# Rework of the per-chunk masked score block in the RWKV prep stage: PSUM placement of the 64x64 head products and the masked copy back into X

A Trainium2 kernel in Tile, reviewed for correctness before it was run.

## The reference

~~~python
import jax, jax.numpy as jnp
from jax import lax
import numpy as np
D_MODEL = 1024
BATCH = 1
SEQ = 512
DEPTH = 2
DEC_BATCH = 1
DEC_SEQ = 32
PAST_LEN = 512
CHUNK = 64
N_MEM = 256
MEM_HEADS = 4
MEM_HEAD_DIM = D_MODEL // MEM_HEADS
D_FF = 2816
LRU_WIDTH = D_MODEL // 2
LRU_BLOCKS = 8
LRU_BLOCK = LRU_WIDTH // LRU_BLOCKS
CONV_WIDTH = 4
LRU_C = 8.0
RET_HEADS = 4
RET_WIDTH = D_MODEL // 2
RET_HEAD_DIM = RET_WIDTH // RET_HEADS
ROPE_BASE = 10000.0
L0_IN = 2 * LRU_WIDTH + 4 * RET_WIDTH
RWKV_HEAD = 64
RWKV_HEADS = D_MODEL // RWKV_HEAD
LORA_W = 64
LORA_A = 64
LORA_G = 128
LN_EPS = 1e-5
RWKV_GN_EPS = 64e-5
ALPHA = (2 * DEPTH) ** 0.25
BETA = (8 * DEPTH) ** -0.25
kernel_name = "hybrid_streaming_encoder_step"
def layer_norm(x, g, b, eps=LN_EPS):
    xf = x.astype(jnp.float32)
    mu = xf.mean(-1, keepdims=True)
    var = jnp.square(xf - mu).mean(-1, keepdims=True)
    return ((xf - mu) * lax.rsqrt(var + eps) * g + b).astype(x.dtype)
def post_norm(x, sub, g, b):
    return layer_norm(ALPHA * x + sub, g, b)
def swiglu(x, w_up, w_down):
    gate, up = jnp.split(x @ w_up, 2, axis=-1)
    return (jax.nn.silu(gate) * up) @ w_down
def causal_conv(x, buf, w, b):
    T = x.shape[1]
    xpad = jnp.concatenate([buf.astype(x.dtype), x], axis=1)
    y = b + sum(xpad[:, j:j + T] * w[j] for j in range(CONV_WIDTH))
    return y, xpad[:, T:]
def rg_lru(x, h0, w_a, b_a, w_x, b_x, lam):
    B, T, _ = x.shape
    xb = x.reshape(B, T, LRU_BLOCKS, LRU_BLOCK)
    r = jax.nn.sigmoid(jnp.einsum('btgi,gij->btgj', xb, w_a).reshape(B, T, LRU_WIDTH) + b_a)
    i = jax.nn.sigmoid(jnp.einsum('btgi,gij->btgj', xb, w_x).reshape(B, T, LRU_WIDTH) + b_x)
    log_a = -LRU_C * jax.nn.softplus(-lam.astype(jnp.float32)) * r.astype(jnp.float32)
    a = jnp.exp(log_a)
    u = jnp.sqrt(-jnp.expm1(2.0 * log_a)) * (i * x).astype(jnp.float32)
    u = u.at[:, 0].add(a[:, 0] * h0.astype(jnp.float32))
    def combine(c1, c2):
        a1, b1 = c1
        a2, b2 = c2
        return a1 * a2, a2 * b1 + b2
    _, h = lax.associative_scan(combine, (a, u), axis=1)
    return h.astype(x.dtype), h[:, -1].astype(h0.dtype)
def rotary(x, pos):
    half = x.shape[-1] // 2
    inv_freq = ROPE_BASE ** (-jnp.arange(half, dtype=jnp.float32) / half)
    ang = pos.astype(jnp.float32)[:, None] * inv_freq[None, :]
    cos = jnp.cos(ang)[None, :, None, :]
    sin = jnp.sin(ang)[None, :, None, :]
    xf = x.astype(jnp.float32)
    x1, x2 = xf[..., :half], xf[..., half:]
    return jnp.concatenate([x1 * cos - x2 * sin, x1 * sin + x2 * cos], axis=-1)
def retention(q, k, v, s0, chunk):
    B, T, H, dk = q.shape
    dv = v.shape[-1]
    n = T // chunk
    log_g = jnp.log1p(-(2.0 ** (-5.0 - jnp.arange(H, dtype=jnp.float32))))
    qc = q.astype(jnp.float32).reshape(B, n, chunk, H, dk)
    kc = (k.astype(jnp.float32) * dk ** -0.5).reshape(B, n, chunk, H, dk)
    vc = v.astype(jnp.float32).reshape(B, n, chunk, H, dv)
    idx = jnp.arange(chunk, dtype=jnp.float32)
    diff = idx[:, None] - idx[None, :]
    dmask = jnp.where(diff >= 0, jnp.exp(log_g[:, None, None] * jnp.maximum(diff, 0.0)), 0.0)
    scores = jnp.einsum('bnihd,bnjhd->bnhij', qc, kc) * dmask
    inner = jnp.einsum('bnhij,bnjhv->bnihv', scores, vc)
    zeta = jnp.exp(log_g[:, None] * (chunk - 1.0 - idx)[None, :])
    kv_chunk = jnp.einsum('bnjhd,hj,bnjhv->bnhdv', kc, zeta, vc)
    chunk_decay = jnp.exp(log_g * chunk)[None, :, None, None]
    def step(S, kv):
        return chunk_decay * S + kv, S
    s_last, s_prev = lax.scan(step, s0.astype(jnp.float32), jnp.moveaxis(kv_chunk, 1, 0))
    s_prev = jnp.moveaxis(s_prev, 0, 1)
    xi = jnp.exp(log_g[None, :] * (idx[:, None] + 1.0))[:, :, None]
    cross = jnp.einsum('bnihd,bnhdv->bnihv', qc, s_prev) * xi
    return (inner + cross).reshape(B, T, H, dv), s_last
def mixer_ab(x, pos, conv_buf, h0, s0, w_in, conv_w, conv_b, lru_wa, lru_ba, lru_wx, lru_bx,
             lru_lambda, ret_gn_g, ret_gn_b, w_out):
    B, T, _ = x.shape
    xa, ga, q, k, v, g = jnp.split(x @ w_in, 6, axis=-1)
    xc, new_buf = causal_conv(xa, conv_buf, conv_w, conv_b)
    h, h_last = rg_lru(xc, h0, lru_wa, lru_ba, lru_wx, lru_bx, lru_lambda)
    ya = h * jax.nn.gelu(ga)
    q = rotary(q.reshape(B, T, RET_HEADS, RET_HEAD_DIM), pos)
    k = rotary(k.reshape(B, T, RET_HEADS, RET_HEAD_DIM), pos)
    v = v.reshape(B, T, RET_HEADS, RET_HEAD_DIM)
    o, s_last = retention(q, k, v, s0, min(CHUNK, T))
    o = layer_norm(o, ret_gn_g.reshape(RET_HEADS, RET_HEAD_DIM), ret_gn_b.reshape(RET_HEADS, RET_HEAD_DIM))
    yb = o.reshape(B, T, RET_WIDTH).astype(x.dtype) * jax.nn.silu(g)
    y = jnp.concatenate([ya, yb], axis=-1) @ w_out
    return y, (new_buf, h_last, s_last.astype(s0.dtype))
def mixer_c(x, shift_buf, s0, mu, w_rkv, w0, w1, w2, a0, a1, a2, g1, g2, k_k, k_a, r_k,
            gn_g, gn_b, w_out):
    B, T, D = x.shape
    f32 = jnp.float32
    x_prev = jnp.concatenate([shift_buf.astype(x.dtype), x[:, :-1]], axis=1)
    xm = x[None] + (x_prev - x)[None] * mu[:, None, None, :]
    rkv = jnp.einsum('pbtd,pde->pbte', xm[:3], w_rkv)
    r, k, v = rkv[0], rkv[1], rkv[2]
    w = -jax.nn.softplus(-(w0 + jnp.tanh(xm[3] @ w1) @ w2)) - 0.5
    decay = jnp.exp(-jnp.exp(w.astype(f32)))
    iclr = jax.nn.sigmoid(a0 + (xm[4] @ a1) @ a2)
    g = jax.nn.sigmoid(xm[5] @ g1) @ g2
    hs = lambda t: t.reshape(B, T, RWKV_HEADS, RWKV_HEAD).astype(f32)
    r, k, v, decay, iclr = hs(r), hs(k), hs(v), hs(decay), hs(iclr)
    kk = k * k_k.reshape(RWKV_HEADS, RWKV_HEAD)
    kk = kk / jnp.maximum(jnp.linalg.norm(kk, axis=-1, keepdims=True), 1e-12)
    k = k * (1.0 + (iclr - 1.0) * k_a.reshape(RWKV_HEADS, RWKV_HEAD))
    def step(S, inp):
        r_t, w_t, k_t, v_t, kk_t, b_t = inp
        sa = jnp.einsum('bhvk,bhk->bhv', S, -kk_t)
        S = S * w_t[:, :, None, :] + sa[..., None] * b_t[:, :, None, :] + v_t[..., None] * k_t[:, :, None, :]
        return S, jnp.einsum('bhvk,bhk->bhv', S, r_t)
    tm = lambda t: jnp.moveaxis(t, 1, 0)
    s_last, o = lax.scan(step, s0.astype(f32), (tm(r), tm(decay), tm(k), tm(v), tm(kk), tm(kk * iclr)))
    o = jnp.moveaxis(o, 0, 1)
    o = layer_norm(o, gn_g.reshape(RWKV_HEADS, RWKV_HEAD), gn_b.reshape(RWKV_HEADS, RWKV_HEAD), RWKV_GN_EPS)
    o = o + (r * k * r_k).sum(-1, keepdims=True) * v
    y = (o.reshape(B, T, D).astype(x.dtype) * g) @ w_out
    return y, (x[:, -1:].astype(shift_buf.dtype), s_last.astype(s0.dtype))
def cross_attn(x, mem_k, mem_v, w_q, w_o):
    B, T, D = x.shape
    q = (x @ w_q).reshape(B, T, MEM_HEADS, MEM_HEAD_DIM)
    s = jnp.einsum('bthd,bmhd->bhtm', q, mem_k).astype(jnp.float32) * MEM_HEAD_DIM ** -0.5
    p = jax.nn.softmax(s, axis=-1).astype(x.dtype)
    o = jnp.einsum('bhtm,bmhd->bthd', p, mem_v).reshape(B, T, D)
    return o @ w_o
def run_trunk(x, pos, mem_k, mem_v, states, ln_g, ln_b, ffn_up, ffn_down, xa_q, xa_o, mixer_params):
    new_states = []
    for layer in range(DEPTH):
        x = post_norm(x, 0.5 * swiglu(x, ffn_up[layer, 0], ffn_down[layer, 0]), ln_g[layer, 0], ln_b[layer, 0])
        if layer % 2 == 0:
            y, st = mixer_ab(x, pos, *states[layer], *mixer_params[layer])
        else:
            y, st = mixer_c(x, *states[layer], *mixer_params[layer])
        x = post_norm(x, y, ln_g[layer, 1], ln_b[layer, 1])
        x = post_norm(x, cross_attn(x, mem_k[layer], mem_v[layer], xa_q[layer], xa_o[layer]),
                      ln_g[layer, 2], ln_b[layer, 2])
        x = post_norm(x, 0.5 * swiglu(x, ffn_up[layer, 1], ffn_down[layer, 1]), ln_g[layer, 3], ln_b[layer, 3])
        new_states.append(st)
    return x, new_states
def setup_inputs(seed: int = 0) -> dict:
    key = jax.random.key(seed)
    ks = iter(jax.random.split(key, 64))
    f32 = jnp.float32
    def nrm(shape, scale):
        return scale * jax.random.normal(next(ks), shape, f32)
    def uni(shape, lo, hi):
        return jax.random.uniform(next(ks), shape, f32, minval=lo, maxval=hi)
    D = D_MODEL
    lam_p = uni((LRU_WIDTH,), 0.9, 0.999)
    return {
        'x_prompt': nrm((BATCH, SEQ, D), 1.0),
        'x_sample': nrm((DEC_BATCH, DEC_SEQ, D), 1.0),
        'mem_prompt': nrm((BATCH, N_MEM, D), 1.0),
        'state_conv0': nrm((DEC_BATCH, CONV_WIDTH - 1, LRU_WIDTH), 1.0),
        'state_lru0': nrm((DEC_BATCH, LRU_WIDTH), 0.5),
        'state_ret0': nrm((DEC_BATCH, RET_HEADS, RET_HEAD_DIM, RET_HEAD_DIM), 0.5),
        'state_shift1': nrm((DEC_BATCH, 1, D), 1.0),
        'state_wkv1': nrm((DEC_BATCH, RWKV_HEADS, RWKV_HEAD, RWKV_HEAD), 0.5),
        'cache_mem_k': nrm((DEPTH, DEC_BATCH, N_MEM, MEM_HEADS, MEM_HEAD_DIM), 1.0),
        'cache_mem_v': nrm((DEPTH, DEC_BATCH, N_MEM, MEM_HEADS, MEM_HEAD_DIM), 1.0),
        'ln_g': 1.0 + nrm((DEPTH, 4, D), 0.02),
        'ln_b': nrm((DEPTH, 4, D), 0.02),
        'ffn_up': nrm((DEPTH, 2, D, 2 * D_FF), D ** -0.5),
        'ffn_down': nrm((DEPTH, 2, D_FF, D), BETA * D_FF ** -0.5),
        'xa_q': nrm((DEPTH, D, D), D ** -0.5),
        'xa_k': nrm((DEPTH, D, D), D ** -0.5),
        'xa_v': nrm((DEPTH, D, D), D ** -0.5),
        'xa_o': nrm((DEPTH, D, D), BETA * D ** -0.5),
        'l0_w_in': nrm((D, L0_IN), D ** -0.5),
        'l0_conv_w': nrm((CONV_WIDTH, LRU_WIDTH), CONV_WIDTH ** -0.5),
        'l0_conv_b': nrm((LRU_WIDTH,), 0.01),
        'l0_lru_wa': nrm((LRU_BLOCKS, LRU_BLOCK, LRU_BLOCK), LRU_BLOCK ** -0.5),
        'l0_lru_ba': nrm((LRU_WIDTH,), 0.01),
        'l0_lru_wx': nrm((LRU_BLOCKS, LRU_BLOCK, LRU_BLOCK), LRU_BLOCK ** -0.5),
        'l0_lru_bx': nrm((LRU_WIDTH,), 0.01),
        'l0_lru_lambda': jnp.log(lam_p) - jnp.log1p(-lam_p),
        'l0_ret_gn_g': 1.0 + nrm((RET_WIDTH,), 0.02),
        'l0_ret_gn_b': nrm((RET_WIDTH,), 0.02),
        'l0_w_out': nrm((LRU_WIDTH + RET_WIDTH, D), BETA * (LRU_WIDTH + RET_WIDTH) ** -0.5),
        'l1_mu': uni((6, D), 0.0, 1.0),
        'l1_w_rkv': nrm((3, D, D), D ** -0.5),
        'l1_w0': uni((D,), -6.5, -1.5),
        'l1_w1': nrm((D, LORA_W), D ** -0.5),
        'l1_w2': nrm((LORA_W, D), 0.1 * LORA_W ** -0.5),
        'l1_a0': nrm((D,), 0.1),
        'l1_a1': nrm((D, LORA_A), D ** -0.5),
        'l1_a2': nrm((LORA_A, D), 0.1 * LORA_A ** -0.5),
        'l1_g1': nrm((D, LORA_G), D ** -0.5),
        'l1_g2': nrm((LORA_G, D), LORA_G ** -0.5),
        'l1_k_k': 0.85 + nrm((D,), 0.05),
        'l1_k_a': 1.0 + nrm((D,), 0.05),
        'l1_r_k': nrm((RWKV_HEADS, RWKV_HEAD), 0.1),
        'l1_gn_g': 1.0 + nrm((D,), 0.02),
        'l1_gn_b': nrm((D,), 0.02),
        'l1_w_out': nrm((D, D), BETA * D ** -0.5),
    }
def reference(x_prompt, x_sample, mem_prompt, state_conv0, state_lru0, state_ret0, state_shift1, state_wkv1,
              cache_mem_k, cache_mem_v, ln_g, ln_b, ffn_up, ffn_down, xa_q, xa_k, xa_v, xa_o,
              l0_w_in, l0_conv_w, l0_conv_b, l0_lru_wa, l0_lru_ba, l0_lru_wx, l0_lru_bx, l0_lru_lambda,
              l0_ret_gn_g, l0_ret_gn_b, l0_w_out, l1_mu, l1_w_rkv, l1_w0, l1_w1, l1_w2, l1_a0, l1_a1, l1_a2,
              l1_g1, l1_g2, l1_k_k, l1_k_a, l1_r_k, l1_gn_g, l1_gn_b, l1_w_out):
    params_ab = (l0_w_in, l0_conv_w, l0_conv_b, l0_lru_wa, l0_lru_ba, l0_lru_wx, l0_lru_bx, l0_lru_lambda,
                 l0_ret_gn_g, l0_ret_gn_b, l0_w_out)
    params_c = (l1_mu, l1_w_rkv, l1_w0, l1_w1, l1_w2, l1_a0, l1_a1, l1_a2, l1_g1, l1_g2, l1_k_k, l1_k_a,
                l1_r_k, l1_gn_g, l1_gn_b, l1_w_out)
    mixer_params = (params_ab, params_c)
    Bp, Tp, _ = x_prompt.shape
    dt = x_prompt.dtype
    pos_p = jnp.arange(Tp, dtype=jnp.int32)
    mem_k_p = jnp.einsum('bmd,lde->lbme', mem_prompt, xa_k).reshape(DEPTH, Bp, N_MEM, MEM_HEADS, MEM_HEAD_DIM)
    mem_v_p = jnp.einsum('bmd,lde->lbme', mem_prompt, xa_v).reshape(DEPTH, Bp, N_MEM, MEM_HEADS, MEM_HEAD_DIM)
    zero_states = ((jnp.zeros((Bp, CONV_WIDTH - 1, LRU_WIDTH), dt), jnp.zeros((Bp, LRU_WIDTH), dt),
                    jnp.zeros((Bp, RET_HEADS, RET_HEAD_DIM, RET_HEAD_DIM), dt)),
                   (jnp.zeros((Bp, 1, D_MODEL), dt), jnp.zeros((Bp, RWKV_HEADS, RWKV_HEAD, RWKV_HEAD), dt)))
    y_prompt, st_p = run_trunk(x_prompt, pos_p, mem_k_p, mem_v_p, zero_states, ln_g, ln_b, ffn_up, ffn_down,
                               xa_q, xa_o, mixer_params)
    Ts = x_sample.shape[1]
    pos_s = PAST_LEN + jnp.arange(Ts, dtype=jnp.int32)
    sample_states = ((state_conv0, state_lru0, state_ret0), (state_shift1, state_wkv1))
    y_sample, st_s = run_trunk(x_sample, pos_s, cache_mem_k, cache_mem_v, sample_states, ln_g, ln_b, ffn_up,
                               ffn_down, xa_q, xa_o, mixer_params)
    (p_conv0, p_lru0, p_ret0), (p_shift1, p_wkv1) = st_p
    (s_conv0, s_lru0, s_ret0), (s_shift1, s_wkv1) = st_s
    return (y_prompt, y_sample, mem_k_p, mem_v_p, p_conv0, p_lru0, p_ret0, p_shift1, p_wkv1,
            s_conv0, s_lru0, s_ret0, s_shift1, s_wkv1)
_drawn_inputs = setup_inputs
def setup_inputs(seed=0):
    import zlib
    import numpy as np
    out = dict(_drawn_inputs(seed))
    spreads = {}
    factors = {'l0_lru_ba': 8.0,
     'l0_lru_bx': 8.0,
     'l0_ret_gn_g': 8.0,
     'l0_ret_gn_b': 8.0,
     'l1_w1': 8.0,
     'l1_w2': 8.0,
     'l1_gn_g': 8.0,
     'l1_gn_b': 8.0}
    for name, (base, spread) in spreads.items():
        noise = np.random.default_rng([zlib.crc32(name.encode()), seed]).standard_normal(out[name].shape)
        drawn = base * np.exp(spread * noise) if base else spread * noise
        out[name] = __import__('jax').numpy.asarray(drawn.astype(out[name].dtype))
    for name, factor in factors.items():
        out[name] = (out[name] * factor).astype(out[name].dtype)
    return out
~~~

## The kernel before

This version failed with a data race:

~~~text
PsumBankConflict: PSUM bank conflict (core 0): PE WRITE(mm1_64) and the earlier PE WRITE(mm1_64) both use PSUM bank 1, partitions 0-31, and nothing orders them: the earlier instruction is PE instruction #13836 and engine PE is only synchronized with PE instructions through #13765. PSUM collision: two Tensor Engine matmuls from different row tiles (stationary operands at SBUF partitions 0 and 64, tiling mode 64x64) write the same PSUM bank quadrant (partitions 0-63 and 0-63) without ordering. The PE array runs different row tiles of one tiling mode concurrently; on trn2 this is NRT error 1004 (PSUM_COLLISION) at 4 or more fp32 columns per matmul and silently wrong sums at 1-2 columns. Order the two with a semaphore wait, or put them on different banks. (neuron-cc's scheduler fences such pairs, in a pass concourse does not run; Tile serializes the accesses to each PSUM bank.)
Prior Instruction I-17826 :  PE Matmult out=[dt.float32@mm1_64_set:[[512, 64], [1, 64]]] in=[dt.float32@XHA_108_17549_set:[[2048, 64], [1, 64]], dt.float32@W2_110_17551_set:[[2048, 64], [1, 64]]] start_tensor_calc=True stop_tensor_calc=True tile_size=(64, 64) tile_position=(0, 0) 
Current Instruction I-17827 :  PE Matmult out=[dt.float32@mm1_64_set+64:[[512, 64], [1, 64]]] in=[dt.float32@XHA_108_17549_set+131072:[[2048, 64], [1, 64]], dt.float32@W2_110_17551_set+131072:[[2048, 64], [1, 64]]] start_tensor_calc=True stop_tensor_calc=True tile_size=(64, 64) tile_position=(64, 0) 
~~~

Parts that the change does not touch are left out, as marked.

~~~python
import math
from bisect import bisect_right, insort
from contextlib import contextmanager
import numpy as np
import concourse.bass as bass
import concourse.tile as tile
from concourse import mybir
from concourse.hw_specs import get_activation_tables
F32 = mybir.dt.float32
F32R = mybir.dt.float32r
I32 = mybir.dt.int32
AF = mybir.ActivationFunctionType
ALU = mybir.AluOpType
PSUM = bass.MemoryType.PSUM
DRAM = bass.MemoryType.DRAM
D = 1024
NC_ = 8
FF = 2816
NA, NB = 256, 288
NT = NA + NB
ALPHA = 4.0 ** 0.25
EPS = 1e-5
GN_EPS = 64e-5
NSLOT = 5
NRAW = 3
WORK = (4096, 3552)
BAND = 1000000
HOLD = 0.0
PE = 42
PF = 68
LA = 8
LB = 4
SOLO = [("mix1", PE, "xa1", PF)]
LEAD = {"mix0": LA, "ffn01": LB, "mix1": 24}
AHEAD = 4
GSP = 300.0
GE = 300.0
GL = -1.0
GM = -200.0
PUSH = 8
TT = 1
FIN = 1
LN2 = 1
MEM_FILL = 28
LOG_G = np.log1p(-(2.0 ** (-5.0 - np.arange(4, dtype=np.float32)))).astype(np.float32)
DEC = math.exp(-0.5)
def const_arrays():
# ... lines 48 to 79 left out
    m[:64] = m[64:]
    c["wmask"] = m
    r, k = np.arange(32)[:, None], np.arange(32)[None, :]
    same = lambda n: r // n == k // n
    inv = np.stack([-1 * ((k > r) & same(8)), -1 * ((k < r) & same(8)), (k > r) & same(16) & ~same(8), (k > r) & ~same(16), r == k],
                   1).astype(np.float32)
    c["winv"] = np.tile(inv, (4, 1, 1))
# ... lines 87 to 142 left out
class Clock:
# ... lines 144 to 149 left out
    def area(self, ap):
        t = ap.tensor
        if ap.space == DRAM:
            q, f = slice(0, 1), slice(0, 1)
            size = 1
        else:
            (ps, pn), rest = ap.ap[0], ap.ap[1:]
            p0, f0 = divmod(ap.offset, ps)
            size = ps // 32 + 1
            q = slice(p0 // 32, (p0 + pn - 1) // 32 + 1)
            f = slice(f0 // 32, (f0 + sum((n - 1) * st for st, n in rest)) // 32 + 1)
        c = self.cells.get(t.name)
        if c is None:
# ... lines 163 to 315 left out
TABLES = {AF.Silu: ("silu",), AF.Gelu_apprx_tanh: ("gelu",), AF.Tanh: ("gelu", "silu", "exp"), AF.Exp: ("ln", "exp"),
          AF.Ln: ("ln",), AF.Sqrt: ("sqrt",)}
class Kern(Clock):
# ... lines 319 to 325 left out
    def plan(self, eng, dur, outs, ins, queue=None):
        s = self.op(eng, dur, outs, [t for t in ins if t is not None and not isinstance(t, (int, float))], self.band, queue)
        self.tc.cur_priority = 10000000 + int(s) + self.band * (BAND if self.band > 0 else 0000)
    def mm(self, out, lhsT, rhs, start=True, stop=True, side=1):
        n = free_size(rhs)
        m = out.shape[0]
        if lhsT.dtype == F32R:
            cost = n / 2.4 + 13 if n >= 256 else max(4 * n / 2.4, m / 1.2) + 2
        elif m > 64 and side == 1:
            cost = max(4 * n / 2.4, 2 * m / 1.2) + 15
        else:
            cost = (4 * n / 2.4 + 2 * m / 1.2) / side + 2
        self.plan("pe", cost, [out], [lhsT, rhs])
        self.nc.tensor.matmul(out, lhsT, rhs, start=start, stop=stop)
# ... lines 340 to 476 left out
    def setup_weights(self):
        self.slots = Res(self, [self.wslot(k) for k in range(NSLOT)])
        self.raws = Res(self, [self.pool.tile([128, 8, 128], F32, name="wr%d" % k) for k in range(NRAW)])
# ... lines 480 to 566 left out
    def slot(self, tag, shape, dt=F32):
        self.uid += 1
        t = self.pool.tile(shape, dt, tag=tag, name="%s_%d" % (tag, self.uid))
# ... lines 570 to 575 left out
def bc(ap, shape):
    return ap.to_broadcast(shape)
def build(tc, ins, outs, consts, stages=None):
    nc = tc.nc
    K = Kern(tc, ins, outs, consts, stages)
    with tc.tile_pool(name="sb", bufs=1) as pool, tc.tile_pool(name="ps", bufs=1, space=PSUM) as psp, \
            tc.tile_pool(name="dr", bufs=1, space=DRAM) as drp:
        K.pool, K.psp, K.drp = pool, psp, drp
        K.mmb = Res(K, [psp.tile([128, 512], F32, name="mm%d" % k) for k in range(4)])
        K.aux = Res(K, [psp.tile([128, 512], F32, name="ax%d" % k) for k in range(4)])
        K.setup_weights()
        K.ar = Arenas([Arena(pool.tile([128, n], F32, name="arena%d" % k), n) for k, n in enumerate(WORK)])
# ... lines 588 to 590 left out
VEC = {}
def load_params(K):
    nc, i = K.nc, K.i
    yield event(K, "x", "B")
    K.bones = K.pool.tile([128, 128], F32, name="bonest")
    K.dma(K.bones, K.c["bones"])
    K.cent = K.pool.tile([128, 128], F32, name="centt")
# ... lines 598 to 613 left out
    K.pv = K.pool.tile([128, tot], F32, name="pv")
    col = 0
    for g in groups:
        blk = yield from K.ar.take((128,))
        st, = blk
        r = 0
        for n, ap, k in g:
            K.dma(st[r:r + k], ap)
            VEC[n] = col + r
            r += k
        ps = yield from K.aux.take()
        K.tr(ps[:, :r], st[:r])
        K.vcopy(K.pv[:, col:col + r], ps[:, :r])
        K.aux.give(ps)
        blk.free()
        col += r
    K.lng2 = K.pool.tile([128, 64], F32, name="lng2")
    K.ts(K.lng2, K.pv[:, VEC["ln_g"]:VEC["ln_g"] + 64], -0.5)
    K.gng2 = K.pool.tile([128, 8], F32, name="gng2")
# ... lines 633 to 636 left out
def setup_consts(K):
    nc, pool, c = K.nc, K.pool, K.c
    K.ident = pool.tile([128, 128], F32, name="identt")
    K.dma(K.ident, c["ident"])
    K.ones = pool.tile([128, 128], F32, name="onest")
    K.memset(K.ones, 1.0 / D)
    K.eps = pool.tile([128, 4], F32, name="epst")
    K.memset(K.eps[:, 0:1], EPS)
    K.memset(K.eps[:, 1:2], 64 * GN_EPS)
def program(K):
    setup_consts(K)
    A, B = Half("A", NA, 0), Half("B", NB, NA)
# ... lines 649 to 687 left out
    K.ov = K.pool.tile([128, 48], F32, name="ov")
# ... lines 689 to 728 left out
PIECES = [(0, 8), (8, 15), (15, 22)]
W_IN = [k * 4 + j for j in range(4) for k in (1, 0, 5, 2, 3, 4)]
# ... lines 731 to 758 left out
def load_x(K, h):
# ... lines 760 to 772 left out
    for src, t0, m, st in parts:
        for q in range(2):
            ps = yield from K.aux.take()
            p3 = ps.rearrange("p (a b) -> p a b", a=4)
            for c in range(4):
                K.tr(p3[:, c, :m], st[:m, (q * 4 + c) * 128:(q * 4 + c) * 128 + 128])
            d = (slice(None), slice(q * 4, q * 4 + 4), slice(t0, t0 + m))
            K.act(h.xh[d], p3[:, :, :m])
            K.tt(h.xl[d], p3[:, :, :m], h.xh[d].bitcast(F32), ALU.subtract)
# ... lines 782 to 912 left out
def post_ln(K, h, l, e, whole=False, final=False):
    n, x = h.n, h.x
    col = (l * 4 + e) * 8
    yield K.params
    K.task[7] = -1
# ... lines 918 to 926 left out
    rsqrt2(K, q, t, cm, 0)
    gb = lambda c: (K.lng2[:, col + c:col + c + 1], vec(K, "ln_b", col + c))
    def first(c):
        K.tt(x[:, c], x[:, c], pm, ALU.subtract)
# ... lines 931 to 961 left out
def mem_kv(K):
# ... lines 963 to 976 left out
    K.kt = [K.drp.tile([1024, 256], F32, name="kt%d" % l) for l in range(2)]
    K.vt = [K.drp.tile([256, 1024], F32, name="vt%d" % l) for l in range(2)]
# ... lines 979 to 1147 left out
def setup_mix0(K):
# ... lines 1149 to 1167 left out
    K.tail = K.pool.tile([128, 4, 3], F32, name="tail")
    K.hlast = K.pool.tile([128, 4], F32, name="hlast")
    hb = K.pool.tile([128, 8], F32, name="hb")
# ... lines 1171 to 1175 left out
    q = K.pool.tile([128, 6, 4], F32, name="spl")
# ... lines 1177 to 1192 left out
    K.c8 = K.pool.tile([128, 4], F32, name="c8")
# ... lines 1194 to 1323 left out
def retain(K, h, hd, qb, kb, vb, sil, hh, hl):
# ... lines 1325 to 1343 left out
    for ci, (t0, L) in enumerate(chunks):
        zero = not isb and ci == 0
        S = s2 if L == 32 else K.ret[:, hd]
# ... lines 1347 to 1355 left out
        yield K.done()
        p2 = yield from K.aux.take()
        K.mm(p2[:L, 0:128], m[:L, :L], vt[:L], stop=zero)
        if not zero:
            K.mm(p2[:L, 0:128], qx[:, t0:t0 + L], S, start=False)
        K.mm(p2[:, 128:256], kt[:L], vt[:L])
        K.act(o[:L, ci], p2[:L, 0:128])
        if zero:
            K.vcopy(S, p2[:, 128:256])
        else:
            K.stt(S, S, float(np.exp(LOG_G[hd].astype(np.float64) * L)), p2[:, 128:256], ALU.mult, ALU.add)
        K.aux.give(p2)
        K.bn(st[:L, 18 + ci * 2:20 + ci * 2], st[:L, ci * 6:ci * 6 + 6], o[:L, ci])
        yield K.done()
# ... lines 1370 to 1392 left out
def setup_mix1(K):
# ... lines 1394 to 1398 left out
    K.winv = lc[:, 2560:2720].rearrange("p (k t) -> p k t", k=5)
    K.wmask, K.sgn = lc[:, 2816:2880], lc[:, 2880:2881]
    K.dma(K.w2a2[0:64], i["l1_w2"])
    K.dma(K.w2a2[64:128], i["l1_a2"])
    K.dma(K.g2, i["l1_g2"])
    K.gmemset(K.smask, 1.0)
    K.gmemset(K.smask[:, ::32], 0.0)
    K.dma(K.wmask, c["wmask"])
    K.dma(K.winv, c["winv"])
    K.dma(K.sgn, c["sgn"])
    K.xlast = K.pool.tile([128, 8], F32, name="xlast")
    event(K, "lc1").fire(K)
def lora_weights(K, h):
# ... lines 1412 to 1420 left out
    for t, u, nm, p in ((g1, gm, "l1_g1", 5), (wa[:, :, 0:64], wm[:, :, 0:64], "l1_w1", 3),
                        (wa[:, :, 64:128], wm[:, :, 64:128], "l1_a1", 4)):
        yield K.ready([t])
        K.dma(t, K.i[nm].rearrange("(c p) m -> p c m", p=128))
        K.gtt(u, t, vec(K, "mu", p * 8, 8)[:, :, None].to_broadcast(list(t.shape)))
    event(K, "l1w", h.name).fire(K)
def mixer1(K, h):
# ... lines 1428 to 1465 left out
        for c in range(8):
            xm = blk.aps[0][:, c % 2]
            K.stt(xm, dx[:, c], mu(p, c), x[:, c], ALU.mult, ALU.add)
            split(K, h.xh[:, c], h.xl[:, c], xm, c)
            if c == 1:
                t1 = K.done()
        blk.free()
        yield t1
        dst[p] = K.slot({2: "V", 1: "HL", 0: "HH"}[p] + h.name, [128, 8, n])
        for j in range(8):
            ps = yield from K.linear(h, h.xh, h.xl)
            K.act(dst[p][:, j], ps[:, :n])
            K.mmb.give(ps)
            yield
    h.r, h.k, h.v = dst[0], dst[1], dst[2]
    event(K, "proj", h.name).fire(K)
    if not isb:
        K.spawn(wkv(K), 0)
    yield event(K, "wkv", h.name)
    unlimit(h.solo)
    if not isb:
        give_kv(K, "VA")
    yield K.done()
    yh = K.slot("HH" + h.name, [128, 8, n], F32R)
    yl = K.slot("XL" + h.name, [128, 8, n], F32R)
    for c in range(8):
        split(K, yh[:, c], yl[:, c], h.k[:, c], c)
    for j in range(8):
        ps = yield from K.linear(h, yh, yl)
        yield from out_piece(K, h, j, ps)
        yield
    h.xh = K.slot("XH" + h.name, [128, 8, n], F32R)
    h.xl = K.slot("XL" + h.name, [128, 8, n], F32R)
def wkv_norm(K, w):
    for b, (h, t0, L) in enumerate(w.blk):
        yield event(K, "chain", b)
        F = 8 * L
        o = h.k[:, :, t0:t0 + L]
        v, q = (w.nb[:, k:k + F].rearrange("p (a b) -> p a b", a=8) for k in (0, 512))
        bv = lambda t: t[:, :, None].to_broadcast([128, 8, L])
        yield K.done()
        ps = yield from w.pl.take()
        p3 = ps[:, :F].rearrange("p (a b) -> p a b", a=8)
        K.mm(p3, K.cent, o)
        K.act(v, p3, AF.Square)
        yield K.done()
        pv = yield from w.pb.take()
        p4 = pv[:, :F].rearrange("p (a b) -> p a b", a=8)
        K.mm(p4, K.bones, v)
        rsqrt2(K, q, p4, v, 1)
        w.pb.give(pv)
        K.tt(o, p3, q)
        w.pl.give(ps)
        K.tt(o, o, bv(K.gng2))
        K.tt(o, o, h.r[:, :, t0:t0 + L], ALU.add)
        K.tt(o, o, bv(vec(K, "gn_b", 0, 8)), ALU.add)
        yield
        ps = yield from w.pl.take()
        for j in range(8):
            K.mm(ps[:, j * L:j * L + L], K.g2[:, j * 128:j * 128 + 128], h.tg[:, t0:t0 + L])
        K.tt(o, o, ps[:, :F].rearrange("p (a b) -> p a b", a=8))
        w.pl.give(ps)
        if b in (3, 8):
            event(K, "wkv", h.name).fire(K)
        yield
def wkv(K):
    nc = K.nc
    A, B = K.A, K.B
    w = K.w = type("W", (), {})()
    slots, raws = yield from K.lend(3, 1)
    tags = ["W%d" % t[2] for t in slots]
    w.units = Res(K, [])
    for t in ("XHA", "XLA"):
        units(K, w, t, 2048)
    kl = K.slot(tags[0], [128, 2, 2, 8, 64])
    w.kls = Res(K, [kl[:, 0], kl[:, 1]])
    kt = K.slot(tags[1], [128, 2, 16, 64])
    w.kt = [kt[:, 0], kt[:, 1]]
    for t in w.kt:
        K.vcopy(t[0:64], K.ident[0:64, None, 0:64].to_broadcast([64, 16, 64]))
    K.qt.give("Q1", "P0")
    tb = K.slot(tags[2], [128, 2048])
    w.z = [tb[:, k:k + 256] for k in range(0, 1536, 256)]
    nt = K.slot("P1", [128, 1152])
    w.z2 = [nt[:, 0:512], nt[:, 512:1024]]
    w.tb = [tb[:, 1536:1792], tb[:, 1792:2048], None]
    w.y = [K.slot("Q0", [128, 16, 64]), raws[0].rearrange("p a (b v) -> p (a b) v", v=64)]
    w.blk = [(A, 64 * b, 64) for b in range(4)] + [(B, 64 * b, 64) for b in range(4)] + [(B, 256, 32)]
    w.pc = Res(K, [K.pool.tile([64, 8, 2], F32, name="pc%d" % k) for k in range(6)])
    w.chunks = [(b, c) for b, (h, t0, L) in enumerate(w.blk) for c in range(L // 32)]
    w.ck, w.kl, w.gone = {}, {}, ()
    ar = K.ar.parts[0]
    top = yield from ar.top(2816)
    nb = yield from K.ar2.take((1280,))
    w.nb, w.tb[2] = nb.aps[0][:, :1024], nb.aps[0][:, 1024:]
    w.a = [ar.t[:, top + 512 * k:top + 512 * k + 512] for k in range(5)]
    w.rs = ar.t[:, top + 2560:top + 2816].rearrange("p (g v) -> p g v", g=4)
    a3 = yield from K.aux.take(3)
    m2 = yield from K.mmb.take(2)
    w.cb, w.pl, w.pb = a3[:2], Res(K, a3[2:]), Res(K, m2)
    w.ps = w.pb
    evs = [K.spawn(f(K, w), 0, p)
           for f, p in ((wkv_prep, -1), (wkv_solve, -2), (wkv_load, -3), (wkv_chain, -4), (wkv_norm, -1))]
    for e in evs:
        yield e
    ar._put(top)
    nb.free()
    K.qt.give("Q0", "P1")
    give_kv(K, "VB")
    K.aux.give(*a3)
    K.mmb.give(*m2)
    K.raws.give(*raws)
    K.slots.give(*[K.wslot(t[2]) for t in slots])
def units(K, w, tag, size):
    t = K.slot(tag, [128, size])
    w.units.give((tag, t[:, 0:2048].rearrange("p (c h t) -> p c h t", c=2, h=16)))
def wkv_turn(K, w):
    w.gone = ("XHA", "XLA")
    w.units.free = [u for u in w.units.free if u[2][0] not in w.gone]
    for t in ("XHB", "XLB"):
        units(K, w, t, 2304)
def wkv_prep(K, w):
    nc = K.nc
    for b, (h, t0, L) in enumerate(w.blk):
        nch = L // 32
        yield event(K, "proj", h.name)
        F = 8 * L
        r, k, v = (t[:, :, t0:t0 + L] for t in (h.r, h.k, h.v))
        a1, a2, a3, a4, a5 = (t[:, :F].rearrange("p (a b) -> p a b", a=8) for t in w.a)
        flat = lambda t: t.rearrange("p a b -> p (a b)")
        vb = lambda nm: vec(K, nm, 0, 8)[:, :, None].to_broadcast([128, 8, L])
        K.tt(a4, k, vb("k_k"))
        K.act(a5, a4, AF.Square)
        pn = yield from w.pb.take()
        K.mm(pn[:, :F], K.bones, flat(a5))
        K.ts(flat(a5), pn[:, :F], 1e-24, op0=ALU.max)
        w.pb.give(pn)
        rsqrt2(K, a3, a5, a1)
        K.stt(a4, a4, -0.5, a3, ALU.mult, ALU.mult)
        for q, t, nm in ((0, a1, "w0"), (64, a3, "a0")):
            ps = yield from w.pb.take()
            for j in range(8):
                K.mm(ps[:, j * L:j * L + L], K.w2a2[q:q + 64, j * 128:j * 128 + 128], h.tw[q:q + 64, t0:t0 + L])
            K.tt(t, ps[:, :F].rearrange("p (a b) -> p a b", a=8), vb(nm), ALU.add)
            w.pb.give(ps)
            K.act(t, t, AF.Exp, scale=-1.0)
            K.act(t, t, AF.Ln, bias=1.0)
            K.act(t, t, AF.Exp, scale=-1.0)
        yield
        K.scan(flat(a2), K.smask[:, :F], flat(a1), 0.0)
        K.act(a1, a2, AF.Exp, scale=-DEC)
        K.act(a2, a2, AF.Exp, scale=DEC)
        ic, P, Pv, kk = a3, a1, a2, a4
        K.stt(a5, ic, -1.0, vb("k_a"), ALU.add, ALU.mult)
        K.stt(k, a5, 1.0, k, ALU.add, ALU.mult)
        K.tt(a3, kk, ic)
        yield
        if b == 4:
            wkv_turn(K, w)
        tx, X = yield from w.units.take()
        KL = w.kl[b] = yield from w.kls.take()
        by = lambda t: t.rearrange("p j (c t) -> p c j t", t=32)
        kb = KL[:, :nch].rearrange("p c j (s t) -> p s c j t", s=2)
        xv = X[:, :nch].rearrange("p c (j e) (s t) -> p e s c j t", e=2, s=2)
        K.tt(kb[:, 0], by(k), by(Pv))
        K.tt(kb[:, 1], by(a3), by(Pv))
        K.tt(xv[:, 0, 0], by(r), by(P))
        K.tt(xv[:, 0, 1, :, :, 1:32], by(kk)[:, :, :, 1:32], by(P)[:, :, :, 0:31])
        K.vcopy(xv[:, 0, 1, :, :, 0], by(kk)[:, :, :, 0])
        yield
        yield lambda: b == 0 or event(K, "cut", b - 1).set
        n = 128 * nch
        cut = lambda t: t[:, :n].rearrange("p (g t) -> p g t", t=32)
        mk = lambda i: K.winv[:, i:i + 1].to_broadcast([128, 4 * nch, 32])
        ps = yield from w.pb.take()
        up, lo = cut(ps[:, :256]), cut(ps[:, 256:])
        for out, x, y in ((up, KL, X), (lo, X, KL)):
            for c in range(nch):
                for hd in range(16):
                    j, e = divmod(hd, 2)
                    g, q = divmod(hd, 4)
                    u = slice(64 * e, 64 * e + 64)
                    x1, y1 = (t[u, c, j if t is KL else 2 * j, 32:64] for t in (x, y))
                    K.mm(out[32 * q:32 * q + 32, 4 * c + g], x1, y1, side=4)
        et, ft, d, dt = (cut(w.z[i]) for i in range(4))
        K.tt(dt, up, mk(0))
        K.tt(d, lo, mk(1))
        K.tt(et, up, mk(2))
        K.tt(ft, up, mk(3))
        w.pb.give(ps)
        event(K, "kb", b).fire(K)
        yield
        for c in range(nch):
            PC = yield from w.pc.take()
            w.ck[b, c] = (X[:, c], KL[:, c], PC, tx, X)
            for e in range(2):
                K.vcopy(PC[:, :, e], P[64 * e:64 * e + 64, :, 32 * c + 31])
            ps = yield from w.pb.take()
            for j in range(8):
                for e in range(2):
                    p, col = 64 * (j % 2), ((j // 2) * 2 + e) * 64
                    u = slice(64 * e, 64 * e + 64)
                    K.mm(ps[p:p + 64, col:col + 64], KL[u, c, j], X[u, c, 2 * j], side=4)
            x2 = X[:, c].rearrange("p (j e) t -> p e j t", e=2)
            K.act(x2[0:64, 1], x2[64:128, 0])
            x4 = X[:, c].rearrange("p (a p2 e) t -> p p2 a e t", p2=2, e=2)
            for p in range(2):
                u = slice(64 * p, 64 * p + 64)
                K.tt(x4[64:128, p], ps[u].rearrange("p (a e t) -> p a e t", a=4, e=2),
                     K.wmask[u, None, None, :].to_broadcast([64, 4, 2, 64]))
            w.pb.give(ps)
            event(K, "kl", b, c).fire(K)
            yield
        K.tt(a2, r, k)
        K.tt(a2, a2, vb("r_k"))
        pn = yield from w.pb.take()
        K.mm(pn[:, :F], K.bones, flat(a2))
        K.tt(r, pn[:, :F].rearrange("p (a b) -> p a b", a=8), v)
        w.pb.give(pn)
def wkv_solve(K, w):
    nc = K.nc
    for b, (h, t0, L) in enumerate(w.blk):
        nch = L // 32
        n = 128 * nch
        yield event(K, "kb", b)
        yield lambda: b < 3 or event(K, "chain", b - 3).set
        view = lambda t: t.rearrange("p (g t) -> p g t", t=32)
        cut = lambda t: view(t[:, :n])
        m = lambda k: K.winv[:, k:k + 1].to_broadcast([128, 4 * nch, 32])
        et, ft, d, dt, idt, id2, gt, id4, iw, iw2 = (cut(w.z[k]) for k in (0, 1, 2, 3, 4, 5, 2, 3, 5, 2))
        d2, t8, t16 = (w.z2[k].rearrange("p (s n) -> p s n", s=2)[:, :, :n].rearrange("p s (g t) -> p s g t", t=32)
                       for k in (0, 1, 0))
        def product(out, left, right):
            for g in range(4 * nch):
                for q in range(4):
                    u = slice(32 * q, 32 * q + 32)
                    K.mm(out[u, g], left[u, g], right[u, g], side=4)
        def bank():
            ps = yield from w.ps.take()
            return ps, cut(ps[:, :256]), cut(ps[:, 256:])
        K.tt(idt, dt, m(4), ALU.add)
        yield
        ps, p, pt = yield from bank()
        product(p, dt, d)
        product(pt, d, dt)
        both = ps.rearrange("p (s n) -> p s n", s=2)[:, :, :n].rearrange("p s (g t) -> p s g t", t=32)
        K.act(d2, both)
        K.tt(id2, p, m(4), ALU.add)
        w.ps.give(ps)
        yield
        ps, p, pt = yield from bank()
        product(p, d2[:, 1], d2[:, 0])
        product(pt, id2, idt)
        K.tt(id4, p, m(4), ALU.add)
        K.act(gt, pt)
        w.ps.give(ps)
        yield
        ps, p, pt = yield from bank()
        product(p, gt, id4)
        product(pt, id4, gt)
        both = ps.rearrange("p (s n) -> p s n", s=2)[:, :, :n].rearrange("p s (g t) -> p s g t", t=32)
        K.act(t8, both)
        w.ps.give(ps)
        yield
        ps, p, pt = yield from bank()
        product(p, et, t8[:, 0])
        K.tt(iw, m(4), p, ALU.subtract)
        w.ps.give(ps)
        yield
        ps, p, pt = yield from bank()
        product(p, t8[:, 1], iw)
        product(pt, iw, t8[:, 1])
        both = ps.rearrange("p (s n) -> p s n", s=2)[:, :, :n].rearrange("p s (g t) -> p s g t", t=32)
        K.act(t16, both)
        w.ps.give(ps)
        yield
        ps, p, pt = yield from bank()
        product(p, ft, t16[:, 0])
        K.tt(iw2, m(4), p, ALU.subtract)
        w.ps.give(ps)
        event(K, "cut", b).fire(K)
        yield
        ps, p, pt = yield from bank()
        product(p, iw2, t16[:, 1])
        K.act(cut(w.tb[b % 3]), p)
        w.ps.give(ps)
        event(K, "prep", b).fire(K)
        yield
def wkv_load(K, w):
    for ci, (b, c) in enumerate(w.chunks):
        h, t0, L = w.blk[b]
        yield event(K, "kl", b, c)
        KL = w.ck[b, c][1]
        yield lambda: ci < 2 or event(K, "done", ci - 2).set
        KT = w.kt[ci % 2]
        for q in range(2):
            ps = yield from w.pl.take()
            for g in range(4):
                K.tr(ps[0:64, g * 128:g * 128 + 128], KL[:, 4 * q + g])
            K.act(KT[64:128, 8 * q:8 * q + 8], ps[0:64].rearrange("p (g v) -> p g v", g=8), AF.Identity, scale=K.sgn[0:64])
            w.pl.give(ps)
            yield
        if c == L // 32 - 1:
            w.kls.give(w.kl[b])
        Y = w.y[ci % 2]
        for q in range(2):
            ps = yield from w.pl.take()
            for j in range(4):
                K.tr(ps[0:32, j * 128:j * 128 + 128], h.v[:, 4 * q + j, t0 + 32 * c:t0 + 32 * c + 32])
            K.act(Y[64:96, 8 * q:8 * q + 8], ps[0:32].rearrange("p (g v) -> p g v", g=8))
            w.pl.give(ps)
            yield
        event(K, "load", ci).fire(K)
def state_out(K, w, Y, dst):
    blk = yield from K.ar.take((16, 64))
    st, = blk
    for q in range(2):
        ps = yield from w.pl.take()
        for g in range(8):
            K.tr(ps[0:64, g * 64:g * 64 + 64], Y[0:64, 8 * q + g])
        K.act(st[0:64, 8 * q:8 * q + 8], ps[0:64].rearrange("p (g k) -> p g k", g=8))
        w.pl.give(ps)
    K.gdma(dst.rearrange("h v k -> v h k"), st[0:64])
    yield K.done()
    blk.free()
def wkv_chain(K, w):
    nc = K.nc
    K.gmemset(w.y[0][0:64], 0.0)
    b0, b1 = w.cb
    pr, pu = b0[:, :256], b0[:, 256:]
    RS = w.rs
    for ci, (b, c) in enumerate(w.chunks):
        h, t0, L = w.blk[b]
        Y, Yn, TB = w.y[ci % 2], w.y[(ci + 1) % 2], w.tb[b % 3].rearrange("p (g t) -> p g t", t=32)
        if L == 32:
            blk = yield from K.ar.take((16, 64))
            st, = blk
            yield K.ready([st])
            K.dma(st[0:64], K.i["state_wkv1"][0].rearrange("h v k -> v h k"))
            yield K.done()
            for q in range(2):
                for g in range(8):
                    K.tr(b1[0:64, g * 64:g * 64 + 64], st[0:64, 8 * q + g])
                K.act(Y[0:64, 8 * q:8 * q + 8], b1[0:64].rearrange("p (g k) -> p g k", g=8))
            blk.free()
        yield event(K, "load", ci)
        yield K.done()
        X, KL, PC, tx, pair = w.ck[b, c]
        KT = w.kt[ci % 2]
        for hd in range(16):
            g, q = divmod(hd, 4)
            K.mm(pr[32 * q:32 * q + 32, g * 64:g * 64 + 64], X[0:96, hd, 32:64], Y[0:96, hd], side=4)
        K.act(RS, pr.rearrange("p (g v) -> p g v", g=4))
        yield event(K, "prep", b)
        yield K.done()
        for g in range(4):
            for q in range(4):
                u = slice(32 * q, 32 * q + 32)
                K.mm(pu[u, g * 64:g * 64 + 64], TB[u, 4 * c + g], RS[u, g], side=4)
        yg = Y.rearrange("p (g q) v -> p q g v", q=4)
        for q in range(4):
            f = K.vcopy if q % 4 == 3 else K.act
            f(yg[96:128, q], pu[32 * q:32 * q + 32].rearrange("p (g v) -> p g v", g=4))
        yield K.done()
        for k in range(16):
            g, q = divmod(k, 2)
            K.mm(b1[64 * q:64 * q + 64, g * 64:g * 64 + 64], KT[:, 8 * q + g], Y[:, 8 * q + g], side=2)
        pc = PC.rearrange("p j e -> p (j e)")
        for q in range(2):
            yn = Yn[0:64, 8 * q:8 * q + 8]
            K.tt(yn, b1[64 * q:64 * q + 64].rearrange("p (g v) -> p g v", g=8),
                 pc[:, 8 * q:8 * q + 8, None].to_broadcast([64, 8, 64]))
        t = K.done()
        for hd in range(16):
            j, e = divmod(hd, 2)
            K.mm(pr[64 * e:64 * e + 64, j * 32:j * 32 + 32], Y[:, hd], X[:, hd, 0:32], side=2)
        K.act(h.k[:, :, t0 + 32 * c:t0 + 32 * c + 32], pr.rearrange("p (j t) -> p j t", j=8))
        event(K, "done", ci).fire(K)
        w.pc.give(PC)
        if c == L // 32 - 1:
            if tx not in w.gone:
                w.units.give((tx, pair))
            event(K, "chain", b).fire(K)
            if b == 7:
                yield from state_out(K, w, Yn, K.o["p_wkv"][0])
            if b == 8:
                yield from state_out(K, w, Yn, K.o["s_wkv"][0])
        yield t
def place_tables(nc):
    sets = get_activation_tables(nc.arch)
    common = set.intersection(*sets.values())
    for bb in [b.bb for b in nc.bb_map.values()]:
        ins = bb.instructions
        use = [(k, i.func) for k, i in enumerate(ins) if type(i).__name__ == "InstActivation" and i.func not in common]
        loads, p, last = [], 0, -1
        while p < len(use):
            best = None
            for name, fs in sets.items():
                e = p
                while e < len(use) and use[e][1] in fs:
                    e += 1
                if best is None or e > best[0]:
                    best = (e, name)
            early = AF.Ln in sets[best[1]]
            loads.append((last + 1 if early and p else use[p][0], best[1]))
            last = use[best[0] - 1][0]
            p = best[0]
        if not loads:
            continue
        out, at = [], 0
# ... lines 1876 to 1884 left out
INS = ['x_prompt', 'x_sample', 'mem_prompt', 'state_conv0', 'state_lru0', 'state_ret0', 'state_shift1', 'state_wkv1',
# ... lines 1886 to 1889 left out
OUTS = [("y_prompt", (1, 512, 1024)), ("y_sample", (1, 32, 1024)), ("mem_k", (2, 1, 256, 4, 256)),
# ... lines 1891 to 1893 left out
STAGES = ["ffn00", "mix0", "xa0", "ffn10", "ffn01", "mix1", "xa1", "ffn11"]
def kernel(**inputs):
# ... lines 1896 to 1899 left out
    for name in INS:
        a = np.ascontiguousarray(inputs[name])
        arrays["in_" + name] = a
        ins[name] = nc.dram_tensor("in_" + name, a.shape, mybir.dt.from_np(a.dtype), kind="ExternalInput").ap()
    for name, a in const_arrays().items():
        arrays["in_c_" + name] = a
        consts[name] = nc.dram_tensor("in_c_" + name, a.shape, mybir.dt.from_np(a.dtype), kind="ExternalInput").ap()
    for name, shape in OUTS:
        outs[name] = nc.dram_tensor("out_" + name, shape, F32, kind="ExternalOutput").ap()
# ... lines 1909 to 1914 left out
~~~

## The change

For each 32-step chunk, the prep stage multiplies the scaled k/b rows of every head by its r/kk columns, masks the 64x64 result causally, and stores it in partitions 64-127 of X so that the chain can contract state, v and sa in one matmul. The product for head `2j+e` reads operand partitions `64e..64e+63`. The new version writes it to the same partitions of the PSUM bank at column `j*64`, so each PE row tile owns its own output quadrants. Two masked multiplies, one per head parity, then move the bank into X.

~~~diff
--- before.py
+++ after.py
@@ -1662,18 +1662,15 @@
                 K.vcopy(PC[:, :, e], P[64 * e:64 * e + 64, :, 32 * c + 31])
             ps = yield from w.pb.take()
             for j in range(8):
                 for e in range(2):
-                    p, col = 64 * (j % 2), ((j // 2) * 2 + e) * 64
                     u = slice(64 * e, 64 * e + 64)
-                    K.mm(ps[p:p + 64, col:col + 64], KL[u, c, j], X[u, c, 2 * j], side=4)
+                    K.mm(ps[u, j * 64:j * 64 + 64], KL[u, c, j], X[u, c, 2 * j], side=2)
             x2 = X[:, c].rearrange("p (j e) t -> p e j t", e=2)
             K.act(x2[0:64, 1], x2[64:128, 0])
-            x4 = X[:, c].rearrange("p (a p2 e) t -> p p2 a e t", p2=2, e=2)
-            for p in range(2):
-                u = slice(64 * p, 64 * p + 64)
-                K.tt(x4[64:128, p], ps[u].rearrange("p (a e t) -> p a e t", a=4, e=2),
-                     K.wmask[u, None, None, :].to_broadcast([64, 4, 2, 64]))
+            for e in range(2):
+                u = slice(64 * e, 64 * e + 64)
+                K.tt(x2[64:128, e], ps[u].rearrange("p (j t) -> p j t", j=8), K.wmask[u, None, :].to_broadcast([64, 8, 64]))
             w.pb.give(ps)
             event(K, "kl", b, c).fire(K)
             yield
         K.tt(a2, r, k)
~~~

## The check

The check is the build for the chip, then a run in the instruction-level simulator with its race detector on. The run must end, and the outputs must be finite and agree with the reference within bounds. The ways it can end:

A. it passes
B. a data race: two accesses to the same memory (SBUF, PSUM or DRAM) that nothing orders, a PSUM bank conflict among them
C. a semaphore race: a wait that different increments can meet, or an increment or clear that is not ordered with a wait and can change what the wait sees
D. deadlock or hang: instructions wait on each other for ever, whether the build finds the cycle, the simulator stops, or the run times out
E. NaN or inf turns up in an output or on the way
F. wrong values: finite, but they differ from the reference by more than the check allows
G. a read of memory that was never written or still holds another tile's data, or an access out of bounds
H. the build refuses the kernel: no space, an operand or instruction that the hardware rules do not allow, or a check of the builder such as low-precision accumulation
I. the chip stops the program with an error

## The review, before the run

**Reported conflict.** Before, `p = 64 * (j % 2)` let row tile 0 (e=0) and row tile 64 (e=1) both write partitions 0-63 of one bank. Now `K.mm(ps[u, j * 64:j * 64 + 64], KL[u, c, j], X[u, c, 2 * j], side=2)` uses the same `u` for operands and output. Row tile 0 writes quadrants 0-1 and row tile 64 writes quadrants 2-3. All sixteen products keep that mapping, so the failing pair is gone.

**Other row-tiled matmuls the detector may not have reached.**
- `up`/`lo`: K=64, M=32, output quadrant `q = hd % 4`, row tile `e = hd % 2 = q % 2`. Quadrants 0 and 2 see only row tile 0; quadrants 1 and 3 see only row tile 64. Safe.
- `product` in `wkv_solve` and the `pu` loop: operands and output share `32*q`. Safe.
- `pr` from `X[0:96, ...]`, the `b1` update and the output product start at partition 0 and need the full row span. Safe.
- The `st[0:64]` and `Y[0:64]` transposes use row tile 0 only. Safe.
- The two LoRA products (`q` = 0 and 64) are separate takes, and a `K.tt` reads each bank before `give`.

**Bank reuse.** `w.pb` has two banks shared by prep, solve and norm. Each user reads all it wrote before giving the bank back. Tile makes the next writer wait on that reader, which orders the earlier PE writes too. Both new `K.tt` reads precede `w.pb.give(ps)`, and no yield lies between take and give.

**Coverage and layout.** Eight j by two e blocks of 64x64 fill 128x512 exactly, so the bank has no unwritten columns. `ps[u]` viewed as `(j t)` is [64, 8, 64]. `x2[64:128, e]` is [64, 8, 64] over heads `2j+e`, and the mask broadcast has the same shape. Row i, column t of each block is KL_i · X_t, as before. `m[:64] = m[64:]` duplicates the mask, so `wmask[u]` is right for both halves.

**Overwrite order in X.** `x2[64:128, 0]` first holds head `2j+1`. The matmuls read it, `K.act(x2[0:64, 1], x2[64:128, 0])` moves it, and only then does the e=0 multiply overwrite it. Tile keeps both WAR edges.

**Operand rules.** Each multiply has one PSUM and one SBUF tensor input, both starting at `64*e`, so there is no two-SBUF quadrant mismatch. The output starts at partition 64. A shift between input and output partitions is already used in `wkv_load`. Every product has start=True and nothing accumulates, so bit clearing across columns does no harm.

**Numerics downstream.** The solver computes (I+D)(I+D²)(I+D⁴) with D = -L8, then T16 = T8(I - E T8) and T32 = T16(I - F T16), stored transposed for `TB`. This agrees with the recurrence. P and 1/P stay within about e^19.4 per 32 steps, which fp32 holds.

**Least trusted place.** In `wkv_solve`, `iw2` lives in `w.z[2]`, the same buffer as prep's `d`. `event(K, "cut", b).fire(K)` comes before the yield and the last product that reads `iw2`. If prep for b+1 were resumed first, `K.tt(d, lo, mk(1))` would overwrite it in program order and give finite wrong values. Solve is spawned at -2 and prep at -1, and solve has just returned a bank, so solve should go first. The scheduler itself is not shown, and the new cost (`side=2`) shifts its clock a little. The change does not otherwise touch this path.

**Slots and deadlock.** Takes, gives and events keep their count and order: one `pb` take per chunk, one `kl` fire per chunk.

A 0.77, B 0.07, C 0.01, D 0.03, E 0.01, F 0.07, G 0.02, H 0.015, I 0.005

Forecast: A.

## The result

The version gave wrong values.

~~~text
output 0 (1, 512, 1024): relative error 7.097e-02 (under 2e-2 is asked for); farthest at (0, 473, 708): -0.41397881507873535 for 0.630118727684021
output 1 (1, 32, 1024): relative error 5.327e-06 (under 2e-2 is asked for); farthest at (0, 14, 469): -1.5619508028030396 for -1.5619277954101562
output 2 (2, 1, 256, 4, 256): relative error 4.313e-07 (under 2e-2 is asked for); farthest at (0, 0, 62, 0, 82): 4.254739284515381 for 4.254735469818115
output 3 (2, 1, 256, 4, 256): relative error 4.305e-07 (under 2e-2 is asked for); farthest at (0, 0, 203, 0, 205): 2.160008192062378 for 2.1600120067596436
output 4 (1, 3, 512): relative error 4.520e-07 (under 2e-2 is asked for); farthest at (0, 0, 397): 4.320321559906006 for 4.320319175720215
output 5 (1, 512): relative error 2.850e-06 (under 2e-2 is asked for); farthest at (0, 87): -4.385863304138184 for -4.385874271392822
output 6 (1, 4, 128, 128): relative error 3.525e-06 (under 2e-2 is asked for); farthest at (0, 2, 66, 77): -0.3225727677345276 for -0.3224976658821106
output 7 (1, 1, 1024): relative error 1.257e-06 (under 2e-2 is asked for); farthest at (0, 0, 842): -0.23258663713932037 for -0.23258168995380402
output 8 (1, 16, 64, 64): relative error 2.409e-01 (under 2e-2 is asked for); farthest at (0, 8, 26, 31): -11.665346145629883 for -7.979694843292236
output 9 (1, 3, 512): relative error 4.473e-07 (under 2e-2 is asked for); farthest at (0, 0, 41): -0.14528746902942657 for -0.14529085159301758
output 10 (1, 512): relative error 2.994e-06 (under 2e-2 is asked for); farthest at (0, 201): 0.4700070023536682 for 0.46999308466911316
output 11 (1, 4, 128, 128): relative error 3.585e-06 (under 2e-2 is asked for); farthest at (0, 2, 66, 51): -0.815163254737854 for -0.8152161836624146
output 12 (1, 1, 1024): relative error 2.397e-06 (under 2e-2 is asked for); farthest at (0, 0, 729): 0.6450763940811157 for 0.6450842618942261
output 13 (1, 16, 64, 64): relative error 6.288e-06 (under 2e-2 is asked for); farthest at (0, 11, 9, 61): 4.908316612243652 for 4.908400535583496
~~~

## The repair

A later version passed the same check. Against the failing version:

~~~diff
--- before.py
+++ after.py
@@ -1734,22 +1734,22 @@
         product(pt, iw, t8[:, 1])
         both = ps.rearrange("p (s n) -> p s n", s=2)[:, :, :n].rearrange("p s (g t) -> p s g t", t=32)
         K.act(t16, both)
         w.ps.give(ps)
         yield
         ps, p, pt = yield from bank()
         product(p, ft, t16[:, 0])
         K.tt(iw2, m(4), p, ALU.subtract)
         w.ps.give(ps)
-        event(K, "cut", b).fire(K)
         yield
         ps, p, pt = yield from bank()
         product(p, iw2, t16[:, 1])
+        event(K, "cut", b).fire(K)
         K.act(cut(w.tb[b % 3]), p)
         w.ps.give(ps)
         event(K, "prep", b).fire(K)
         yield
 def wkv_load(K, w):
     for ci, (b, c) in enumerate(w.chunks):
         h, t0, L = w.blk[b]
         yield event(K, "kl", b, c)
         KL = w.ck[b, c][1]
~~~

## Which parts matter

Each of these was run through the same check:

- only the part of the repair at lines 1743 to 1743 (from `event(K, "cut", b).fire(K)`) of the failing version: was refused by the build ("RuntimeError: nothing can go on: [('half_main', 11), ('half_main', 12), ('wkv', 106), ('wkv_prep', 115), ('wkv_solve', 116), ('wkv_load', 117), ('wkv_chain', 118), ('wkv_norm', 119)] /   line 1906, in kernel: build(tc, ins, outs, consts, STAGES) /   line 590, in build: K.run()")
- only the part of the repair at lines 1747 to 1747 (from `K.act(cut(w.tb[b % 3]), p)`) of the failing version: gave wrong values, as before

## Why

**The fault.** `wkv_solve` tells `wkv_prep` that its scratch is free one product too early. The shared scratch is `w.z`, six 256-column slices of a single tile. In solve, `iw2` is `cut(w.z[2])`. In prep, `et, ft, d, dt = (cut(w.z[i]) for i in range(4))`, so prep's `d` is the same slice.

Prep's only guard on this scratch is `yield lambda: b == 0 or event(K, "cut", b - 1).set`. Past it, prep takes a bank, issues the `up`/`lo` products and writes all four slices, `K.tt(d, lo, mk(1))` among them.

Solve's order in the failing version is:

1. `K.tt(iw2, m(4), p, ALU.subtract)` writes `w.z[2]`.
2. `event(K, "cut", b).fire(K)`.
3. `yield`, then `yield from bank()`, which may wait for one of the two banks that prep, solve and norm share.
4. `product(p, iw2, t16[:, 1])` reads `w.z[2]`.

Between 2 and 4 the scheduler may resume prep for block b+1. Prep then writes its `d` before solve's last product has been issued. In the emitted program the overwrite precedes the read, so the two are properly ordered and the race detector has nothing to report. The last product multiplies by the next block's `d`, which is the negated 8x8-block triangle with no identity. The result in `w.tb[b % 3]` is finite and wrong, and `wkv_chain` uses it for every head of the block.

Only `w.z[2]` is exposed. At the fire, `et`, `ft` and `id4` in `w.z[0]`, `w.z[1]` and `w.z[3]` have had their last reads, and `t16` lives in `w.z2`, which prep never writes.

**The message fits.** Only the prompt output and the prompt state (outputs 0 and 8) are wrong. The sample is block 8, the last one. No later prep can overwrite its `iw2`, and its state is loaded anew from `state_wkv1`. Outputs 1 and 13 are right to about 6e-6. Outputs that do not depend on the wkv recurrence are right too.

**The repair.** It moves the fire to just after `product(p, iw2, t16[:, 1])`, with no yield between them. Any resumed prep now writes `w.z[2]` after those reads in program order, and Tile's write-after-read edge holds the write back. This cures the fault.

The two parts form one move. Adding the later fire while keeping the early one gave wrong values as before, because the early one still releases prep.

Deleting the early fire alone was refused with "nothing can go on". With no `cut` left, prep stops at its guard for block 1, before it can fire `kb` 1. Solve, having finished block 0, waits for `kb` 1 at the top of its loop, and the other stages wait behind those two.

**What the reviewed change had to do with it.** The new PSUM placement and mask multiplies stay as they are in the version that passed. The early fire was already in the version before, which stopped at a PSUM conflict without a comparison of values.

The change raised the modelled cost of these products: `(4*64/2.4 + 2*64/1.2)/side + 2` goes from about 55 to about 109. Whether that moved the resume order, or the order was already bad, is not settled.

The evidence also does not say which of blocks 0 to 7 were hit, or why the scheduler chose prep, since its code is left out. The farthest error, at prompt position 473, lies in block 7. That is consistent with a hit there or earlier.

## On a chip

Wrong values of the same kind are to be expected on a chip (not run): the overwrite stands before the read in the emitted instruction order, so correct synchronisation preserves the mistake. The emitted order is not printed; it is inferred from the code and the repair runs.

## The review in hindsight

The review named the cause as its least trusted place: the slice shared by `iw2` and `d`, the early `cut`, the yield, the finite wrong values. It still forecast A and gave F only 0.07.

The step that went wrong is "Solve is spawned at -2 and prep at -1, and solve has just returned a bank, so solve should go first." It leaned on priorities and a returned bank for the order, while noting itself that "The scheduler itself is not shown".

The printed code speaks against that. After the fire, solve yields and must then take a bank again from a two-bank pool that prep and norm also use. Prep's only condition on solve's scratch has just been made true. The exposure recurs for each of blocks 0 to 7, and one bad resume corrupts a block's result.

"The change does not otherwise touch this path" was true of the text but no defence, because the previous version had stopped before any values were compared.

The clearance of the reworked block was right: its row tiles, coverage, layout and overwrite order all survive in the version that passed.

## What to carry to other kernels

When cooperating generators hand over a scratch buffer by an event, list every read still to be issued after the fire, through all aliases of the slice. If a yield or a pool take lies between the fire and such a read, the handover depends on the scheduler unless another guard in the code holds the next writer back; task priorities alone are no such guard. A race detector stays silent here, because the overwrite and the read are ordered, only in the wrong order. When a change clears an early failure, review the old code behind that failure as well, since its values had not yet been checked.
